# A change to a kernel

A Trainium2 kernel in Tile. Each change is traced through the code before it is run; then its result is given, and at the end why.

## The inputs

From the reference program:

~~~python
D_MODEL = 1024
BATCH = 1
SEQ = 512
DEPTH = 2
CHUNK = 64
Q_BLOCK = 128
CONV_DIM = D_MODEL // 2
CONV_WIDTH = 3
HG_HEADS = 4
HG_DK = 128
HG_DV = (D_MODEL // 2) // HG_HEADS
HG_FDIM = HG_HEADS * HG_DK
HG_WIDTH = HG_HEADS * HG_DV
SB_HEADS = 16
SB_HEAD_DIM = D_MODEL // SB_HEADS
SB_WIDTH = SB_HEADS * SB_HEAD_DIM
D_FF = 4 * D_MODEL
N_EVEN = (DEPTH + 1) // 2
N_ODD = DEPTH // 2
AB_IN = 3 * CONV_DIM + 2 * HG_FDIM + 2 * HG_WIDTH
AB_MIX = CONV_DIM + HG_WIDTH
AB_SPLITS = [CONV_DIM, 2 * CONV_DIM, 3 * CONV_DIM,
             3 * CONV_DIM + HG_FDIM, 3 * CONV_DIM + 2 * HG_FDIM,
             3 * CONV_DIM + 2 * HG_FDIM + HG_WIDTH]
EPS = 1e-6
kernel_name = "hybrid_chunk_causal_conv_hgrn2_stickbreak"
_drawn_inputs = setup_inputs
def setup_inputs(seed: int = 0) -> dict:
    key = jax.random.key(seed)
    ks = jax.random.split(key, 20)
    nrm = lambda k, shape, s: jax.random.normal(k, shape, jnp.float32) * s
    gain = lambda k, shape: 1.0 + 0.02 * jax.random.normal(k, shape, jnp.float32)
    return {
        "x": nrm(ks[0], (BATCH, SEQ, D_MODEL), 1.0),
        "c": nrm(ks[1], (BATCH, D_MODEL), 1.0),
        "ada_w": nrm(ks[2], (DEPTH, D_MODEL, 6 * D_MODEL), 0.5 * D_MODEL ** -0.5),
        "ada_b": nrm(ks[3], (DEPTH, 6 * D_MODEL), 0.02),
        "norm_mix": gain(ks[4], (DEPTH, D_MODEL)),
        "norm_mlp": gain(ks[5], (DEPTH, D_MODEL)),
        "w_in_ab": nrm(ks[6], (N_EVEN, D_MODEL, AB_IN), D_MODEL ** -0.5),
        "conv_w": nrm(ks[7], (N_EVEN, CONV_WIDTH, CONV_DIM), CONV_WIDTH ** -0.5),
        "hg_norm": gain(ks[8], (N_EVEN, HG_WIDTH)),
        "lb_logits": nrm(ks[9], (DEPTH + 1, HG_FDIM), 0.1),
        "w_out_ab": nrm(ks[10], (N_EVEN, AB_MIX, D_MODEL), AB_MIX ** -0.5),
        "w_qkv": nrm(ks[11], (N_ODD, D_MODEL, 3 * SB_WIDTH), D_MODEL ** -0.5),
        "q_norm": gain(ks[12], (N_ODD, SB_HEAD_DIM)),
        "k_norm": gain(ks[13], (N_ODD, SB_HEAD_DIM)),
        "w_out_c": nrm(ks[14], (N_ODD, SB_WIDTH, D_MODEL), SB_WIDTH ** -0.5),
        "mlp_w1": nrm(ks[15], (DEPTH, D_MODEL, D_FF), D_MODEL ** -0.5),
        "mlp_w2": nrm(ks[16], (DEPTH, D_FF, D_MODEL), D_FF ** -0.5),
    }
def setup_inputs(seed=0):
    import zlib
    import numpy as np
    out = dict(_drawn_inputs(seed))
    spreads = {}
    factors = {'norm_mix': 4.766,
     'norm_mlp': 25.162,
     'hg_norm': 178.758,
     'lb_logits': 7.009,
     'q_norm': 200.0,
     'k_norm': 200.0,
     'w_qkv': 8.0,
     'w_out_c': 8.0}
    for name, (base, spread) in spreads.items():
        noise = np.random.default_rng([zlib.crc32(name.encode()), seed]).standard_normal(out[name].shape)
        drawn = base * np.exp(spread * noise) if base else spread * noise
        out[name] = __import__('jax').numpy.asarray(drawn.astype(out[name].dtype))
    for name, factor in factors.items():
        out[name] = (out[name] * factor).astype(out[name].dtype)
    return out
~~~

## The kernel

This version passes the check below. Parts that the changes do not touch are left out, as marked.

~~~python
import heapq
import math
import numpy as np
import concourse.bass as bass
from concourse import mybir
F32 = mybir.dt.float32
F32R = mybir.dt.float32r
PAT = mybir.dt.bfloat16
BF16 = mybir.dt.bfloat16
I32 = mybir.dt.int32
U8 = mybir.dt.uint8
AF = mybir.ActivationFunctionType
ALU = mybir.AluOpType
PSUM = bass.MemoryType.PSUM
P = 128
T = 512
NT = 8
EPS = 1e-6
RK = -1024.0 / 27.0
RN = -2.0
S_NMIX, S_NMLP, S_ADAB, S_CONV, S_HGN, S_LB, S_QN, S_KN, S_END = 0, 16, 32, 128, 140, 144, 156, 157, 158
C_ID, C_O32, C_HS, C_SEL4, C_KEEP = 0, 128, 160, 192, 320
C_SEL, C_LVL, C_NEG, C_END = 320, 832, 1280, 1408
ORDER0 = "x0 x1 x2 x3 x4 x5 x6 x7 a0 b0 w0 a1 b1 w1 a2 b2 w2 a3 b3 w3 a4 b4 w4 a5 b5 w5 a6 b6 w6 a7 b7 w7"
NSQ, NHALF = 5, 1
SHIFT1, SCALE1, GATE1, SHIFT2, SCALE2, GATE2 = range(6)
def constants():
    c = np.zeros((P, C_END), np.float32)
    c[:, C_ID:C_ID + P] = np.eye(P)
    c[:, C_O32:C_O32 + 32] = 1.0 / 128
    for j in range(2):
        c[64 * j:64 * j + 64, C_HS + 16 * j:C_HS + 16 * j + 16] = 1.0 / 64
        c[j:4:2, C_SEL4 + 64 * j:C_SEL4 + 64 * j + 64] = 1.0
    for g in range(4):
        c[32 * g, C_SEL + g * P:C_SEL + g * P + 64] = 1.0
        c[32 * g + 16, C_SEL + g * P + 64:C_SEL + (g + 1) * P] = 1.0
    s = np.arange(P)[:, None]
    t = np.arange(P)[None, :]
    for i in range(7):
        m = 1 << i
        full = (s // (2 * m) == t // (2 * m)) & (s % (2 * m) < m)
        c[:, C_LVL + 64 * i:C_LVL + 64 * (i + 1)] = full[:, np.arange(P) % (2 * m) >= m]
    c[:, C_NEG:C_NEG + P] = np.where(t >= s, 1e30, 0.0)
    return c
class Handle:
    def __init__(self, ring=None, t=None):
        self.ring, self.t, self.root, self.birth = ring, t, self, None
        self.writer, self.readers, self.users, self.end = None, [], 0, 0.0
    def parts(self, n=2):
        return [Part(self) for _ in range(n)]
class Part:
    def __init__(self, root):
        self.root, self.writer, self.readers = root, None, []
    @property
    def t(self):
        return self.root.t
class Ring:
    def __init__(self, make, n):
        self.make, self.slots, self.at, self.gate = make, [None] * n, 0, None
    def new(self):
        return Handle(self)
class Op:
    def __init__(self, eng, dur, fn, prio, at, lat):
        self.eng, self.dur, self.fn, self.prio, self.ready, self.lat = eng, dur, fn, prio, at, lat
        self.succ, self.pending, self.handles, self.births, self.placed = [], 0, [], [], False
class Graph:
    LAT, SELF = 0.3, 0.07
    def __init__(self, **free):
        self.ops, self.free = [], free
    def op(self, eng, dur, fn, r=(), w=(), prio=1, at=-9.0, lat=None, after=()):
        o = Op(eng, dur, fn, prio, at, self.LAT if lat is None else lat)
        deps = list(after)
        for h in r:
            if h.writer is not None:
                deps.append(h.writer)
        for h in w:
            deps += h.readers
            if h.writer is not None:
                deps.append(h.writer)
            elif h.root.birth is not None:
                deps.append(h.root.birth)
            elif h.root.ring is not None:
                o.births.append(h.root)
                h.root.birth = o
# ... lines 85 to 94 left out
    def wait(self, o, deps):
        for d in dict.fromkeys(deps):
            if d is not o:
                d.succ.append(o)
                o.pending += 1
    def chain(self, ops):
        for a, b in zip(ops, ops[1:]):
            self.wait(b, [a])
    def start_of(self, o, free):
        t, taken = max(free, o.ready), {}
        for h in o.births:
# ... lines 106 to 108 left out
            taken[h.ring] = k + 1
            old = h.ring.slots[(h.ring.at + k) % len(h.ring.slots)]
            if old is not None:
                if old.users:
# ... lines 113 to 115 left out
    def run(self):
        free, cands, left = self.free, {}, len(self.ops)
        for i, o in enumerate(self.ops):
            o.seq = i
            if not o.pending:
                cands.setdefault(o.eng, []).append(o)
        while left:
            best = None
            for eng, os in cands.items():
                at = [(t, o) for o in os for t in [self.start_of(o, free.get(eng, 0.0))] if t is not None]
                if at:
                    t0 = min(t for t, o in at)
                    t, o = min(((t, o) for t, o in at if t <= t0 + 1e-6), key=lambda c: (c[1].prio, c[1].seq))
                    if best is None or t < best[0]:
                        best = t, o
            if best is None:
                raise RuntimeError("no op can be placed")
            t, o = best
            cands[o.eng].remove(o)
            for h in o.births:
                r = h.ring
                r.slots[r.at] = h
                h.t = r.make(r.at)
                r.at = (r.at + 1) % len(r.slots)
            o.fn()
            o.placed = True
            free[o.eng] = end = t + o.dur
            for h in o.handles:
                h.users -= 1
                h.end = max(h.end, end)
            for d in o.succ:
                d.ready = max(d.ready, end + (o.lat if d.eng != o.eng else self.SELF if o.eng != "PE" else 0.0))
                d.pending -= 1
                if not d.pending:
                    cands.setdefault(d.eng, []).append(d)
            left -= 1
def act_us(n, psum=False, column=False):
    return 0.094 + n * 0.000833 - 0.042 * psum + 0.093 * column
def dve_us(n):
    return 0.068 + n * 0.00104
def trunk(tc, x_d, c_d, rep_d, small_d, const_d, ada_d, ws_d, win_d, wv_d, woab_d, w1_d, w2_d, wqk_d, wvc_d, woc_d, out_d):
# ... lines 157 to 160 left out
    def pool(name, space=None, stack=es):
        kw = {} if space is None else {"space": space}
        return stack.enter_context(tc.tile_pool(name=name, bufs=1, reuse_waits="tile", **kw))
    base = pool("base")
    wp = pool("wp")
    x = [base.tile([P, T], F32, name=f"x{i}", tag=f"x{i}") for i in range(NT)]
    small = base.tile([P, S_END], F32, name="small")
    cons = base.tile([P, C_KEEP], F32, name="cons")
    modr = base.tile([P, 96], F32, name="modr")
    modc = base.tile([P, 96], F32, name="modc")
    gsc = base.tile([P, 32], F32, name="gsc")
    lb = base.tile([P, 12], F32, name="lb")
    sel = base.tile([P, 512], F32R, name="sel")
    idb = base.tile([P, P], BF16, name="idb")
    negb = base.tile([P, P], BF16, name="negb")
    lvl = base.tile([P, 7 * 64], U8, name="lvl")
    ident = cons[:, C_ID:C_ID + P]
    ones = base.tile([P, P], F32, name="ones")
    o32 = cons[:, C_O32:C_O32 + 32]
    hs = cons[:, C_HS:C_HS + 32]
    sel4 = base.tile([4, P], F32R, name="sel4")
    def halves():
        return (slice(0, 256), slice(256, 512))
    H = halves()
    L0, L1, L2, TN = 8.0, 3.0, 2.5, 2.0
    FULL = slice(0, 512)
    def raw_w(src):
        raw = wp.tile([P, 1024], F32, name="wraw", tag="raw", bufs=3)
        sync.dma_start(raw, src)
        return raw
    def split_w(raw):
        hi = wp.tile([P, 1024], F32R, name="whi", tag="whi", bufs=4)
        act.copy(hi, raw)
        lo = wp.tile([P, 1024], F32R, name="wlo", tag="wlo", bufs=4)
        dve.tensor_tensor(lo, raw, hi.bitcast(F32), op=ALU.subtract)
        return hi, lo
    def load_w(src):
        return split_w(raw_w(src))
    def mm3(ps, w, wc, h, hs, start, stop):
        whi, wlo = w[0][:, wc], w[1][:, wc]
        pe.matmul(ps, whi, h[0][:, hs], start=start, stop=False)
        pe.matmul(ps, whi, h[1][:, hs], start=False, stop=False)
        pe.matmul(ps, wlo, h[0][:, hs], start=False, stop=stop)
    def ks(k):
        return slice(k * P, (k + 1) * P)
    def split(t_, hi, lo, sl=FULL):
        act.copy(hi[:, sl], t_[:, sl])
        dve.tensor_tensor(lo[:, sl], t_[:, sl], hi[:, sl].bitcast(F32), op=ALU.subtract)
    def rsqrt(ms, m, c, y):
        dve.tensor_scalar(m, ms, EPS, None, op0=ALU.add)
        rsqrt_of(m, c, y)
    def rsqrt_of(m, c, y):
        dve.tensor_scalar(y.bitcast(I32), m.bitcast(I32), -0.5, 1597463007.0, op0=ALU.mult, op1=ALU.add)
        dve.tensor_tensor(c, y, y, op=ALU.mult)
        dve.tensor_tensor(c, c, m, op=ALU.mult)
        dve.scalar_tensor_tensor(c, c, -10.0 / 3, c, op0=ALU.add, op1=ALU.mult)
        dve.scalar_tensor_tensor(y, c, 5.0, y, op0=ALU.add, op1=ALU.mult)
        dve.tensor_tensor(c, y, y, op=ALU.mult)
        dve.tensor_tensor(c, c, m, op=ALU.mult)
        dve.scalar_tensor_tensor(y, c, -64.0 / 3, y, op0=ALU.add, op1=ALU.mult)
        return y
    LS = 2.0 ** -44
    eps_b = base.tile([P, 1], F32, name="eps_b")
    ls_b = base.tile([P, 1], F32, name="ls_b")
    def rsqrt_act(ms, a, y):
        act.activation(a, ms, AF.Ln, scale=LS, bias=eps_b)
        act.activation(y, a, AF.Exp, scale=-0.5, bias=ls_b)
        rsqrt_step(ms, a, y)
    def rsqrt_step(ms, a, y):
        dve.scalar_tensor_tensor(a, ms, EPS, y, op0=ALU.add, op1=ALU.mult)
        dve.tensor_tensor(a, a, y, op=ALU.mult)
        dve.scalar_tensor_tensor(y, a, -3.0, y, op0=ALU.add, op1=ALU.mult)
    def log_exp_tables():
        tc.keep_in_program_order(act.preload_act_table_set("natural_log_exp_and_others"))
    adap_s = ExitStack()
    adap = pool("adap", stack=adap_s)
    mx_s = ExitStack()
    mp = pool("mix", stack=mx_s)
    mps_s = ExitStack()
    mps = pool("mps", PSUM, mps_s)
    def acc():
        return mps.tile([P, T], F32, name="acc", tag="acc", bufs=4)
    def lv():
        return mps.tile([P, T], F32, name="lv", tag="lv", bufs=2)
    def misc():
        return mps.tile([P, T], F32, name="misc", tag="misc", bufs=2)
    sacc = [acc() for _ in range(4)] + [lv() for _ in range(2)]
    msp = [misc()[:, :256] for _ in range(2)]
    sacc += [misc() for _ in range(2)]
    cb = adap.tile([P, 1024], F32, name="cb")
    start_s = ExitStack()
    start_s.enter_context(tc.manual_schedule(engines={mybir.EngineType.PE, mybir.EngineType.DVE, mybir.EngineType.Activation,
                                                      mybir.EngineType.SP}))
    dve.memset(eps_b, LS * EPS)
    dve.memset(ls_b, 0.5 * math.log(LS))
    dve.memset(ones, 1.0 / 1024)
    log_exp_tables()
    c8 = mp.tile([8, P], F32, name="c8")
    s8 = mp.tile([8, P], F32, name="s8")
    rep8 = mp.tile([8, 1024], F32, name="rep8", tag="Ft")
    lg = [small[:, S_LB + 4 * r:S_LB + 4 * r + 4] for r in range(3)]
    mx, ex, rs = lb[:, 8:12], base.tile([P, 12], F32, name="lbe"), lb[:, 4:8]
    gain = adap.tile([P, 32], F32, name="gain")
    adb = adap.tile([P, 96], F32, name="adb")
    def prepare_columns():
        dve.tensor_scalar(gain, small[:, S_NMIX:S_NMIX + 32], 1.0 / RN, None, op0=ALU.mult)
        dve.tensor_copy(adb, small[:, S_ADAB:S_ADAB + 96])
        for l in range(2):
            for v in (SCALE1, SCALE2):
                c = adb[:, l * 48 + v * 8:l * 48 + v * 8 + 8]
                dve.tensor_scalar(c, c, 1.0, None, op0=ALU.add)
    def lower_bound():
        dve.tensor_tensor(mx, lg[0], lg[1], op=ALU.max)
        dve.tensor_tensor(mx, mx, lg[2], op=ALU.max)
        for r in range(3):
            dve.tensor_tensor(ex[:, 4 * r:4 * r + 4], lg[r], mx, op=ALU.subtract)
        act.activation(ex, ex, AF.Exp)
        dve.tensor_tensor(rs, ex[:, 0:4], ex[:, 4:8], op=ALU.add)
        dve.tensor_tensor(rs, rs, ex[:, 8:12], op=ALU.add)
        dve.reciprocal(rs, rs)
        dve.tensor_tensor(lb[:, 0:4], ex[:, 0:4], rs, op=ALU.mult)
        dve.tensor_scalar(lb[:, 4:8], lb[:, 0:4], -1.0, 1.0, op0=ALU.mult, op1=ALU.add)
    def late_constants():
        act.dma_start(cons, const_d[:, :C_KEEP])
        ctmp = [wp.tile([P, 1024], F32, name="ctmp", tag="raw", bufs=3) for _ in range(2)]
        act.dma_start(ctmp[0][:, :640], const_d[:, C_SEL:C_SEL + 640])
        act.dma_start(ctmp[1][:, :448], const_d[:, C_SEL + 640:C_END])
        act.copy(sel, ctmp[0][:, 0:512])
        act.copy(sel4, cons[0:4, C_SEL4:C_SEL4 + P])
        act.copy(lvl[:, 0:P], ctmp[0][:, 512:640])
        act.copy(lvl[:, P:7 * 64], ctmp[1][:, 0:320])
        act.copy(negb, ctmp[1][:, 320:448])
        act.copy(idb, ident)
    def ada_dot(l, v, f, raw):
        scr = adap.tile([P, 1024], BF16, name="ascr", tag="ascr", bufs=1)
        col = l * 48 + v * 8 + f
        dve.tensor_tensor_reduce(out=scr, in0=raw, in1=cb, scale=1.0, scalar=0.0, op0=ALU.mult, op1=ALU.add,
                                 accum_out=modr[:, col:col + 1])
    def ada_piece(l, v, f):
        ada_dot(l, v, f, raw_w(ada_d[l, v, f]))
    def ada_done(l, v, f0, f1):
        c0, c1 = l * 48 + v * 8 + f0, l * 48 + v * 8 + f1
        if v in (SCALE1, SCALE2):
            o = l * 16 + (0 if v == SCALE1 else 8)
            g = (8 if v == SCALE2 else 0) * 2 + l * 8
            o0, o1 = o + f0, o + f1
            dve.tensor_tensor(gsc[:, o0:o1], modr[:, c0:c1], adb[:, c0:c1], op=ALU.add)
            dve.tensor_tensor(gsc[:, o0:o1], gsc[:, o0:o1], gain[:, g + f0:g + f1], op=ALU.mult)
        else:
            dve.tensor_tensor(modc[:, c0:c1], modr[:, c0:c1], adb[:, c0:c1], op=ALU.add)
    def mcol(l, v, f):
        c = l * 48 + v * 8 + f
        return modc[:, c:c + 1]
# ... lines 314 to 318 left out
    def background(n):
        for _ in range(min(n, len(todo))):
            l, v, f = todo.pop(0)
            ada_piece(l, v, f)
            if f == 7:
                ada_done(l, v, 0, 8)
    hT = [None] * NT
    def new_h():
        for i in range(NT):
            hT[i] = (base.tile([P, T], F32R, name=f"hh{i}", tag=f"hh{i}"), base.tile([P, T], F32R, name=f"hl{i}", tag=f"hl{i}"))
    def h_tile(i, y, sl, l, which, ysl):
        t_ = base.tile([P, T], F32, name="nt", tag="nt", bufs=2)
        g = l * 16 + which * 8 + i
        sh = mcol(l, SHIFT1 if which == 0 else SHIFT2, i)
        dve.scalar_tensor_tensor(t_[:, sl], x[i][:, sl], gsc[:, g:g + 1], y[:, ysl], op0=ALU.mult, op1=ALU.mult)
        act.activation(hT[i][0][:, sl], t_[:, sl], AF.Identity, bias=sh)
        dve.scalar_tensor_tensor(hT[i][1][:, sl], t_[:, sl], sh, hT[i][0][:, sl].bitcast(F32), op0=ALU.add, op1=ALU.subtract)
    class Norm:
        def __init__(self, l, which, direct):
            self.l, self.which, self.direct = l, which, direct
            self.acc, self.begun, self.sq = None, set(), {}
        def add(self, o, sl):
            hs = [h for h in H if sl.start <= h.start < sl.stop]
            if o not in self.direct and not self.begun.intersection(h.start for h in hs):
                if self.acc is None:
                    self.acc = base.tile([P, T], F32, name="nss", tag="nss")
                self.begun.update(h.start for h in hs)
                act.activation(self.acc[:, sl], x[o][:, sl], AF.Square)
                return
            q = base.tile([P, T], F32, name="nsq", tag="nsq", bufs=2)
            act.activation(q[:, sl], x[o][:, sl], AF.Square)
            if o in self.direct:
                for h in hs:
# ... lines 352 to 354 left out
        def finish(self, ps, hf):
            sl = H[hf]
            parts = [self.acc] + [self.sq[o, sl.start] for o in self.direct]
            for i, q in enumerate(parts):
                pe.matmul(ps, ones, q[:, sl], start=(i == 0), stop=(i == len(parts) - 1))
            a = base.tile([P, 256], F32, name="na", tag="na")
            y = base.tile([P, 256], F32, name="ny", tag="ny", bufs=2)
            rsqrt_act(ps, a, y)
            for i in range(NT):
                h_tile(i, y, sl, self.l, self.which, slice(0, 256))
    def x_add(o, ps, sl, l, v):
        dve.scalar_tensor_tensor(x[o][:, sl], ps, mcol(l, v, o), x[o][:, sl], op0=ALU.mult, op1=ALU.add)
    new_h()
    def start():
        S = Graph(SP=1.65, ACT=1.9, DVE=0.95)
        H_ = Handle
        def on(eng, us, fn, r=(), w=(), prio=0, **kw):
            return S.op(eng, us, fn, r, w, prio, **kw)
        def on_dve(n, *a, **kw):
            return on("DVE", dve_us(n), *a, **kw)
        def on_act(n, *a, psum=False, column=False, **kw):
            return on("ACT", act_us(n, psum, column), *a, **kw)
        def load(us, tile_, src, h, eng=sync, **kw):
            return on("SP", us, lambda: eng.dma_start(tile_() if callable(tile_) else tile_, src), (), (h,), lat=0.95, **kw)
        hx, hc, hs8, hrep, hsm = [H_() for _ in range(NT)], H_(), H_(), H_(), H_()
        loads = []
        def load_x(i):
            loads.append(load(0.73, x[i], x_d[i], hx[i]))
        raws, whis, wlos = [Ring(lambda k, n=n, dt=dt, b=b: wp.tile([P, 1024], dt, name=n, tag=n, bufs=b), b)
                            for n, dt, b in (("raw", F32, 3), ("whi", F32R, 4), ("wlo", F32R, 4))]
        er = {v: Ring(lambda k, v=v: mp.tile([P, 1024], F32, name="eraw", tag=f"y{2 * k + (v == SHIFT1)}"), 2) for v in (SCALE1, SHIFT1)}
        nts = Ring(lambda k: base.tile([P, T], F32, name="nt", tag="nt", bufs=2), 2)
        ews, ws = {}, {}
        def load_e(v, f):
            h = ews[v, f] = er[v].new()
            loads.append(load(1.46, lambda: h.t, ada_d[0, v, f], h))
        def load_s(f, src=None):
            h = ws[f] = raws.new()
            loads.append(load(1.46, lambda: h.t, ws_d[f] if src is None else src, h))
        loads.append(load(0.5, c8, c_d, hc))
        loads.append(load(0.5, rep8, rep_d, hrep))
        loads.append(load(0.3, small, small_d, hsm, eng=act))
        for what in ORDER0.split():
            if what[0] == "x":
                load_x(int(what[1]))
            elif what[0] == "w":
                load_s(int(what[1]))
            else:
                load_e(SCALE1 if what[0] == "a" else SHIFT1, int(what[1]))
        load_s(8, wv_d[0])
        on_act(128, lambda: act.activation(s8, c8, AF.Exp, scale=-1.0), (hc,), (hs8,))
        on("DVE", 1.3, lambda: (dve.tensor_scalar(s8, s8, 1.0, None, op0=ALU.add), dve.reciprocal(s8, s8),
                                dve.tensor_tensor(s8, s8, c8, op=ALU.mult)), (hc,), (hs8,))
        hcb, hps = H_().parts(), [H_() for _ in range(8)]
        for j in range(2):
            on("PE", 1.72, lambda j=j: [pe.matmul(sacc[j][:, ks(k)], rep8[:, ks(4 * j + k)], s8, start=(k == 0), stop=(k == 3),
                                                  skip_group_check=True) for k in range(4)], (hs8, hrep), (hps[j],))
            on_dve(T, lambda j=j: dve.tensor_copy(cb[:, j * T:j * T + T], sacc[j]), (hps[j],), (hcb[j],))
        hcol = H_()
        on_dve(300, prepare_columns, (hsm,), (hcol,), 3)
        sqa, hsq = base.tile([P, T], F32, name="nss", tag="nss"), H_()
        sqs = Ring(lambda k: base.tile([P, T], F32, name="nsq", tag="nsq", bufs=2), 2)
        parts = [(sqa, hsq)]
        for i in range(NT):
            if i == 0:
                on_act(T, lambda: act.activation(sqa, x[0], AF.Square), (hx[0],), (hsq,))
            elif i < NSQ:
                q = sqs.new()
                on_act(T, lambda i=i, q=q: act.activation(q.t, x[i], AF.Square), (hx[i],), (q,))
                on_dve(T, lambda q=q: dve.tensor_tensor(sqa, sqa, q.t, op=ALU.add), (q, hsq), (hsq,))
            else:
                t_, q = mp.tile([P, 2, T], F32, name="sqt", tag=("F2", "Q2", "A", "Kt")[i - NSQ])[:, 0], H_()
                on_act(T, lambda i=i, t_=t_: act.activation(t_, x[i], AF.Square), (hx[i],), (q,))
                parts.append((t_, q))
        hm = [H_() for _ in range(2)]
        for n, (t_, q) in enumerate(parts):
            for hf, sl in enumerate(H):
                on("PE", 0.43, lambda n=n, t_=t_, hf=hf, sl=sl: pe.matmul(msp[hf], ones, t_[:, sl], start=(n == 0),
                                                                          stop=(n == len(parts) - 1)), (q,), (hm[hf],))
        a0 = mp.tile([P, T], F32, name="a0", tag="u0")
        y0 = mp.tile([P, 2, T], F32, name="y0", tag="Qt")[:, 0]
        ha, hy = [H_() for _ in range(2)], [H_() for _ in range(2)]
        for hf, sl in enumerate(H):
            on_act(256, lambda hf=hf, sl=sl: act.activation(a0[:, sl], msp[hf], AF.Ln, scale=LS, bias=eps_b), (hm[hf],), (ha[hf],),
                   psum=True, column=True)
            on_act(256, lambda sl=sl: act.activation(y0[:, sl], a0[:, sl], AF.Exp, scale=-0.5, bias=ls_b), (ha[hf],), (hy[hf],),
                   column=True)
            on_dve(1140, lambda hf=hf, sl=sl: rsqrt_step(msp[hf], a0[:, sl], y0[:, sl]), (hm[hf],), (ha[hf], hy[hf]))
        order = []
        for k in range(NT):
            hsc, hsh = H_(), H_()
            for v, h in ((SCALE1, hsc), (SHIFT1, hsh)):
                e = ews[v, k]
                on_dve(1024, lambda v=v, e=e, k=k: ada_dot(0, v, k, e.t), (e, *hcb), (h,), 1)
            on_dve(8, lambda k=k: dve.scalar_tensor_tensor(gsc[:, k:k + 1], modr[:, 8 + k:9 + k], adb[:, 8 + k:9 + k], gain[:, k:k + 1],
                                                           op0=ALU.add, op1=ALU.mult), (hcol,), (hsc,), 1)
            on_dve(8, lambda k=k: dve.tensor_tensor(modc[:, k:k + 1], modr[:, k:k + 1], adb[:, k:k + 1], op=ALU.add), (hcol,), (hsh,), 1)
            t_, hh_, hl_ = nts.new(), [H_() for _ in range(2)], [H_() for _ in range(2)]
            tp_ = t_.parts()
            cuts = [(hf, sl, (hf,)) for hf, sl in enumerate(H)] if k < NHALF else [(0, FULL, (0, 1))]
            for hf, sl, fs in cuts:
                n = sl.stop - sl.start
                on_dve(n + 54, lambda k=k, t_=t_, sl=sl: dve.scalar_tensor_tensor(
                    t_.t[:, sl], x[k][:, sl], gsc[:, k:k + 1], y0[:, sl], op0=ALU.mult, op1=ALU.mult),
                    (hx[k], hsc, *[hy[f] for f in fs]), [tp_[f] for f in fs], 0)
                on_act(n, lambda k=k, t_=t_, sl=sl: act.activation(hT[k][0][:, sl], t_.t[:, sl], AF.Identity, bias=modc[:, k:k + 1]),
                       (hsh, *[tp_[f] for f in fs]), [hh_[f] for f in fs], 0, column=True)
# ... lines 462 to 464 left out
            w = weights_of(S, on_act, on_dve, ws[k], whis.new(), wlos.new())
            for n, (wi, hi_) in enumerate(((0, 0), (1, 0), (0, 1))):
                h = hl_ if hi_ else hh_
                if k == NT - 1:
                    break
                for hf, sl, fs in cuts if not hi_ else [(0, FULL, (0, 1))]:
                    order.append(on("PE", 8 * 0.000417 * (sl.stop - sl.start), lambda k=k, wi=wi, hi_=hi_, sl=sl, w=w: [pe.matmul(
                        sacc[j][:, sl], w[wi].t[:, ks(j)], hT[k][hi_][:, sl], start=(k == 0 and wi == 0 and hi_ == 0 and sl.start == 0),
                        stop=False, skip_group_check=True) for j in range(8)], (w[wi], *[h[f] for f in fs]), hps, 1))
            else:
                continue
            for j in range(8):
                order.append(on("PE", 0.64, lambda k=k, j=j, w=w: [pe.matmul(
                    sacc[j], w[wi].t[:, ks(j)], hT[k][hi_], start=False, stop=(hi_ == 1), skip_group_check=True)
                    for wi, hi_ in ((0, 0), (1, 0), (0, 1))], (*w, *hh_, *hl_), (hps[j],), 1))
        wv0 = weights_of(S, on_act, on_dve, ws[8], whis.new(), wlos.new())
        S.chain(order)
        S.chain(loads)
        S.run()
        return wv0[0].t, wv0[1].t
    def weights_of(S, on_act, on_dve, raw, hi, lo):
        on_act(1024, lambda: act.copy(hi.t, raw.t), (raw,), (hi,), 1)
        on_dve(1024, lambda: dve.tensor_tensor(lo.t, raw.t, hi.t.bitcast(F32), op=ALU.subtract), (raw, hi), (lo,), 1)
        return hi, lo
# ... lines 489 to 492 left out
    order_s = ExitStack()
    order_s.enter_context(tc.manual_schedule(engines={mybir.EngineType.PE}))
    clk, heap, count = [0.0], [], [0]
    def later(delay, fn):
        count[0] += 1
        heapq.heappush(heap, (clk[0] + delay, count[0], fn))
    def run_due(t):
        clk[0] = max(clk[0], t)
        heapq.heappop(heap)[2]()
    def run(gen):
        for dt in gen:
            clk[0] += dt
            while heap and heap[0][0] <= clk[0]:
                run_due(0.0)
    def flush():
        while heap:
            run_due(heap[0][0])
    def steps(gen):
        def go():
            for d in gen:
                later(d, go)
                return
        go()
    Ft = mp.tile([P, 2, T], F32, name="Ft", tag="Ft")
    Qt = mp.tile([P, 2, T], F32, name="Qt", tag="Qt")
    silu = [None] * 4
    def do_hf(ps, F_, j, h):
        act.activation(F_[:, j], ps, AF.Sigmoid)
        dve.tensor_scalar(F_[:, j], F_[:, j], lb[:, 4 + h:5 + h], lb[:, h:h + 1], op0=ALU.mult, op1=ALU.add)
    def do_hg(ps, h):
        silu[h] = mp.tile([P, T], F32, name=f"silu{h}", tag=f"silu{h}")
        act.activation(silu[h], ps, AF.Sigmoid)
        dve.tensor_tensor(silu[h], ps, silu[h], op=ALU.mult)
    act.copy(Qt[:, 0], sacc[0])
    dve.tensor_copy(Qt[:, 1], sacc[1])
    for j in range(2):
        do_hf(sacc[2 + j], Ft, j, j)
    F2 = mp.tile([P, 2, T], F32, name="F2", tag="F2")
    Q2 = mp.tile([P, 2, T], F32, name="Q2", tag="Q2")
    for j in range(2):
        do_hf(sacc[4 + j], F2, j, 2 + j)
    for j in range(2):
        act.copy(Q2[:, j], sacc[6 + j])
    vt = [mp.tile([P, T], F32, name=f"vt{t}", tag=f"vt{t}") for t in range(4)]
    def v_g():
# ... lines 538 to 554 left out
    def lin(i, use, *args):
        ps = acc()
        w = load_w(win_d[i])
        for k in range(NT):
            mm3(ps, w, ks(k), hT[k], FULL, k == 0, k == NT - 1)
            yield 0.64
        use(ps, *args)
    osb = [None] * 4
    def hgrn_pair(hp, F_, Q_):
        K_ = mp.tile([P, 2, T], F32, name="Kt", tag="Kt")
# ... lines 565 to 568 left out
        A = mp.tile([P, 2, T], F32, name="A", tag="A")
        A2 = [mp.tile([P, 768], F32, name=f"A2{j}", tag=f"A2{j}") for j in range(2)]
# ... lines 571 to 578 left out
        def level(i, m):
            ps = lv()
            for j in range(2):
                for c in range(4):
                    qs = Q_[:, j, ks(c)].rearrange("p (n two m) -> p n two m", two=2, m=m)[:, :, 1, :]
                    o_ = ps[:, (4 * j + c) * 64:(4 * j + c + 1) * 64].rearrange("p (n m) -> p n m", m=m)
                    pe.matmul(o_, K_[:, j, ks(c)], qs, start=True, stop=True)
            mask = lvl[:, 64 * i:64 * (i + 1)].rearrange("p (n m) -> p n m", m=m)
            av = A.rearrange("p a (c n two m) -> p (a c) n two m", c=4, two=2, m=m)[:, :, :, 1, :]
            pv = ps.rearrange("p (a n m) -> p a n m", a=8, m=m)
            dve.copy_predicated(av, mask.unsqueeze(1).broadcast_to([P, 8, 64 // m, m]), pv)
            clk[0] += 1.7
# ... lines 591 to 595 left out
        for i in range(1, 9):
# ... lines 597 to 603 left out
            if i < 8:
                nt = mp.tile([P, n], F32, name=f"T{n}", tag=f"T{n}")
# ... lines 606 to 624 left out
        for j in range(2):
# ... lines 626 to 633 left out
            for c in range(2):
                seq.append((po[:, 256:512], vh[c], A2[j][:, 256 + c * 256:512 + c * 256]))
            for n_, (o_, l_, r_) in enumerate(seq):
                pe.matmul(o_, l_, r_, start=(n_ == 0), stop=(n_ == len(seq) - 1), skip_group_check=True)
            osb[h] = mp.tile([P, T], F32, name=f"osb{h}", tag=f"osb{h}")
            act.copy(osb[h], po)
            clk[0] += 2.1
        steps(o_norm() if hp else hgrn_pair(1, F2, Q2))
    y = [None] * NT
    def o_norm():
        yield 2.0
        rows = misc()
        for h in range(4):
            q = base.tile([P, T], F32, name="nsq", tag="nsq", bufs=2)
            act.activation(q, osb[h], AF.Square)
            pe.matmul(rows[32 * h:32 * h + 32], o32, q, start=True, stop=True)
            clk[0] += 0.2
            yield 0.8
        mc = mp.tile([P, 2, T], F32, name="mc", tag="Kt")
        e = mp.tile([P, 2, T], F32, name="e", tag="Ft")[:, 0]
        rsqrt(rows, mc[:, 0], mc[:, 1], e)
        ehl = mp.tile([P, 2, T], F32R, name="ehl", tag="Qt")
        split(e, ehl[:, 0], ehl[:, 1])
        yield 12.0
        for h in range(4):
# ... lines 659 to 662 left out
            hgn = base.tile([P, 1], F32, name=f"hgn{h}")
            dve.tensor_scalar(hgn, small[:, S_HGN + h:S_HGN + h + 1], 1.0 / RK, None, op0=ALU.mult)
            dve.scalar_tensor_tensor(osb[h], osb[h], hgn, bc, op0=ALU.mult, op1=ALU.mult)
            dve.tensor_tensor(osb[h], osb[h], silu[h], op=ALU.mult)
            yh = mp.tile([P, T], F32R, name="ybh", tag=f"vt{h}")
            if h == 0:
                yl01 = mp.tile([P, 2, T], F32R, name="ybl", tag="A")
            yl = yl01[:, h] if h < 2 else mp.tile([P, T], F32R, name="ybl", tag=f"A2{h - 2}")
# ... lines 671 to 679 left out
    def conv(i):
        p3 = []
        for r in range(3):
            yield from lin(4 + 3 * i + r, p3.append)
            background(1)
            if r == 0:
                cv = mp.tile([P, T], F32, name="cv", tag="cv", bufs=2)
                act.copy(cv, p3[0])
            elif r == 1:
                u = mp.tile([P, T + 2], F32, name="u", tag="u")
                pool_e.memset(u[:, 0:2], 0.0)
                dve.tensor_tensor(u[:, 2:T + 2], p3[1], cv, op=ALU.mult)
                cw = [small[:, S_CONV + 4 * r + i:S_CONV + 4 * r + i + 1] for r in range(3)]
                dve.tensor_scalar(cv, u[:, 2:T + 2], cw[2], None, op0=ALU.mult)
                dve.scalar_tensor_tensor(cv, u[:, 1:T + 1], cw[1], cv, op0=ALU.mult, op1=ALU.add)
                dve.scalar_tensor_tensor(cv, u[:, 0:T], cw[0], cv, op0=ALU.mult, op1=ALU.add)
        dve.tensor_tensor(cv, p3[2], cv, op=ALU.mult)
        yy = mp.tile([P, 2, T], F32R, name="yy", tag=f"y{i}")
# ... lines 698 to 705 left out
    nrm = Norm(0, 1, (5, 6, 7))
    order = (4, 5, 6, 7, 0, 1, 2, 3)
    def proj(os, w, sl):
        ps = [acc()[:, :sl.stop - sl.start] for _ in os]
        for part in (order[:4], order[4:]):
            for i, o in enumerate(os):
                for k in part:
                    mm3(ps[i], w[i], ks(k), y[k], sl, k == order[0], k == order[-1])
                    yield 0.00125 * (sl.stop - sl.start)
        for i, o in enumerate(os):
            x_add(o, ps[i], sl, 0, GATE1)
            nrm.add(o, sl)
# ... lines 718 to 720 left out
    for hf in range(2):
# ... lines 722 to 731 left out
    def acc(n=T):
        bank[0] += 1
        b = (bank[0] - 1) % 8
        return pp.tile([P, T], F32, name=f"b{b}", tag=f"b{b}")[:, :n]
    def mlp(l, last, hp, head):
        hid = [None] * 16
        def relu2(j, ps):
            hid[j] = (hp.tile([P, T], F32R, name="hidh", tag=f"hidh{j}"), hp.tile([P, T], F32R, name="hidl", tag=f"hidl{j}"))
            r = hp.tile([P, T], F32, name="relu", tag="relu", bufs=2)
            act.activation(r, ps, AF.Relu)
            s_ = hp.tile([P, T], F32, name="relu2", tag="relu2", bufs=2)
            act.activation(s_, r, AF.Square)
            split(s_, *hid[j])
        nrm = Norm(1, 0, (5, 6, 7)) if not last else None
# ... lines 746 to 783 left out
    def mlp_head(l, nin, hp):
        w = [load_w(w1_d[l, j]) for j in range(3)]
        later(TN, lambda: nin.finish(acc(256), 1))
        hid = [(hp.tile([P, T], F32R, name="hidh", tag=f"hidh{j}"), hp.tile([P, T], F32R, name="hidl", tag=f"hidl{j}"))
               for j in range(3)]
        def head(hf):
            ps = [acc(256) for _ in range(3)]
            for k in range(NT):
                for j in range(3):
                    mm3(ps[j], w[j], ks(k), hT[k], H[hf], k == 0, k == NT - 1)
                yield 0.96
            for j in range(3):
                r = hp.tile([P, T], F32, name="relu", tag="relu", bufs=2)
                act.activation(r[:, :256], ps[j], AF.Relu)
                s_ = hp.tile([P, T], F32, name="relu2", tag="relu2", bufs=2)
                act.activation(s_[:, H[hf]], r[:, :256], AF.Square)
                split(s_, *hid[j], H[hf])
        run(head(0))
# ... lines 802 to 809 left out
    order_s.close()
    order_s.enter_context(tc.manual_schedule(engines={mybir.EngineType.PE, mybir.EngineType.DVE, mybir.EngineType.Activation,
                                                      mybir.EngineType.SP}))
    at_s, ap = ExitStack(), None
    G = Graph(SP=-9.0)
    def ring(where, shape, dt, name, n=1):
        return Ring(lambda k: (where() if callable(where) else where).tile(shape, dt, name=name, tag=name, bufs=n), n)
    def bank_ring(bs):
        r = Ring(lambda k: pp.tile([P, T], F32, name=f"b{bs[k]}", tag=f"b{bs[k]}"), len(bs))
        for k, b in enumerate(bs):
            if b in banks:
                r.slots[k] = tail[banks[b]]
        return r
# ... lines 823 to 830 left out
    def in_ap(shape, dt, name, n=1):
        r = ring(lambda: ap, shape, dt, name, n)
        ap_rings.append(r)
        return r
# ... lines 835 to 843 left out
    def h_parts(tiles):
        ps = [(hi.parts(), lo.parts()) for hi, lo in tiles]
        return [[(hi[hf], lo[hf]) for hi, lo in ps] for hf in range(2)]
    hh = h_parts([[Handle(t=t_) for t_ in hl] for hl in hT])
    def on_act(n, fn, r, w, prio=1, psum=False, column=False, **kw):
        return G.op("ACT", act_us(n, psum, column), fn, r, w, prio, **kw)
    def on_dve(n, fn, r, w, prio=1, **kw):
        return G.op("DVE", dve_us(n), fn, r, w, prio, **kw)
    def on_pe(dur, fn, r, w, prio=0, **kw):
        return G.op("PE", dur, fn, r, w, prio, **kw)
    kg = base.tile([P, 1], F32, name="kg")
    dve.tensor_scalar(kg, small[:, S_QN:S_QN + 1], 0.125 / (RK * RK), None, op0=ALU.mult)
    dve.tensor_tensor(kg, kg, small[:, S_KN:S_KN + 1], op=ALU.mult)
    UNITS = ((1, 0), (2,), (3,))
    def spans_of(i):
        spans, off = [], 0
        for b in UNITS[i]:
            spans.append((b, off, P * (b + 1)))
            off += P * (b + 1)
        return spans, off
    pats = []
    def open_attention():
# ... lines 866 to 869 left out
        pat, at = ap.tile([P, 2560], PAT, name="pat"), 0
# ... lines 871 to 879 left out
    loads = []
    def weights(src):
        raw, hi, lo = raws.new(), whis.new(), wlos.new()
        loads.append(G.op("SP", 1.5, lambda: sync.dma_start(raw.t, src), (), (raw,), 1, lat=2.1))
        on_act(1024, lambda: act.copy(hi.t, raw.t), (raw,), (hi,), 1)
        on_dve(1024, lambda: dve.tensor_tensor(lo.t, raw.t, hi.t.bitcast(F32), op=ALU.subtract), (raw, hi), (lo,), 1)
        return hi, lo
    def mm3h(ps, cut, w, wc, hs_, hs, start, stop, n, **kw):
        h = hs_[0]
        def fn():
            mm3(cut(ps.t), (w[0].t, w[1].t), wc, (h[0].t, h[1].t), hs, start, stop)
        return on_pe(3 * (n * 0.000417 + 0.002), fn, w + tuple(a for h_ in hs_ for a in h_), (ps,), 1, **kw)
    class NormTasks:
        def __init__(self, direct, acc=None, begun=()):
            self.direct, self.acc, self.sq, self.begun = direct, (acc or ring(base, [P, T], F32, "nss").new()).parts(), {}, set(begun)
        def add(self, o, hf):
            sl, acc = H[hf], self.acc[hf]
            if o in self.direct or hf in self.begun:
                q = nsqs.new()
                on_act(256, lambda: act.activation(q.t[:, sl], x[o][:, sl], AF.Square), (xh[o, hf],), (q,), 0)
                if o in self.direct:
                    self.sq[o, hf] = q
                else:
                    on_dve(256, lambda: dve.tensor_tensor(acc.t[:, sl], acc.t[:, sl], q.t[:, sl], op=ALU.add), (q, acc), (acc,), 0)
                return
            self.begun.add(hf)
            on_act(256, lambda: act.activation(acc.t[:, sl], x[o][:, sl], AF.Square), (xh[o, hf],), (acc,), 0)
    def finish(parts, hf, l, which, table, at=-9.0):
        sl, ps, a, y = H[hf], miscs.new(), nass.new(), nys.new()
        for i, q in enumerate(parts):
# ... lines 910 to 926 left out
    QQ, KK, kraw, sqs, rq, oT, vs = {}, {}, {}, {}, {}, {}, {}
# ... lines 928 to 942 left out
    def k_evict(p, ps, cut, sl):
        n = sl.stop - sl.start
        if sl.start == 0:
            kraw[p] = kraws.new()
        sq = sqs[p, 1, sl.start] = nsqs.new()
        on_act(n, lambda: act.copy(kraw[p].t[:, sl], cut(ps.t)), (ps,), (kraw[p],), 0, psum=True)
        on_act(n, lambda: act.activation(sq.t[:, sl], cut(ps.t), AF.Square), (ps,), (sq,), 0, psum=True)
# ... lines 950 to 953 left out
        sl, n = slice(P * bs[0], P * bs[-1] + P), P * len(bs)
# ... lines 955 to 958 left out
        def flip():
            for b in bs:
                pe.transpose(col.t[:, 64 * b:64 * b + 64], row.t[64:, ks(b)], ident[64:, 64:])
# ... lines 962 to 966 left out
    def qk_norm(p):
# ... lines 968 to 975 left out
        def flip():
            for b in range(4):
                pe.transpose(tr.t[0:4, ks(b)], yt.t[:, 4 * b:4 * b + 4].bitcast(F32), ident)
# ... lines 979 to 983 left out
        for j in range(2):
            me, other = slice(64 * j, 64 * j + 64), slice(64 - 64 * j, 128 - 64 * j)
            K_ = stks.new()
# ... lines 987 to 993 left out
        z, om, be = [zts.new() for _ in range(2)], oms.new(), bes.new()
        K_, Q_, y, ny = KK[p], QQ[p], rq[p][2], rq[p][3]
        def logits(j):
            for b, off, n in spans:
                zz, kk = z[j].t[:, off:off + max(256, n)], K_[j].t[:, :max(256, n)]
                pe.matmul(zz, Q_[j].t[:, 0, ks(b)], kk, start=(off == 0), stop=False, skip_group_check=True)
                pe.matmul(zz, Q_[j].t[:, 1, ks(b)], kk, start=False, stop=False, skip_group_check=True)
                pe.matmul(z[j].t[:, off + P * b:off + n], idb, negb, start=False, stop=True, skip_group_check=True)
# ... lines 1002 to 1014 left out
    def unit_t(om, be, i):
        spans, nn = spans_of(i)
        for j in range(2):
            tp = zts.new()
            def flip(j=j, tp=tp):
                for b, off, n in spans:
                    for c in range(b + 1):
                        o_ = off + P * c
                        pe.transpose(tp.t[:, o_:o_ + P], be.t[:, j * nn + o_:j * nn + o_ + P], ident)
            on_pe(nn * 0.0009, flip, (be,), (tp,), 0)
            on_act(nn, lambda j=j, tp=tp: act.copy(om.t[:, j * nn:(j + 1) * nn], tp.t[:, :nn]), (tp,), (om,), 2, psum=True)
# ... lines 1026 to 1032 left out
        def products():
            first = [True, True]
            for b, off, n in spans:
                for c in range(b + 1):
                    for j in range(2):
                        orow = slice(64 * j, 64 * j + 64)
                        hcol = slice((vh + j) * 64, (vh + j + 1) * 64)
                        w0 = j * nn + off + P * c
                        pe.matmul(po.t[orow, P * b - t0:P * (b + 1) - t0], v.t[:, c, hcol], om.t[:, w0:w0 + P],
                                  start=first[j], stop=(c == b), skip_group_check=True)
                        first[j] = False
# ... lines 1044 to 1048 left out
    def qk_stream(p):
        ops = []
        for s in range(2):
            w, ps = weights(wqk_d[p, s]), accs.new()
            ops += [mm3h(ps, whole, w, ks(k), (hh[0][k], hh[1][k]), FULL, k == 0, k == NT - 1, T) for k in range(NT)]
            (k_evict if s else q_evict)(p, ps, whole, FULL)
        mean_squares(p, (0, 1, 2, 3), 0)
        qk_norm(p)
        return ops
# ... lines 1058 to 1065 left out
                    def fn(t=t, t2=t2, tt=tt, k=k, ps=ps):
                        o_ = ps.t[:, tt * 256:(tt + 1) * 256]
                        wc = slice((k % 4) * 256, (k % 4 + 1) * 256)
                        h_, l_ = [a.t[:, ks(t)] for a in h[t2][k]]
                        wh, wl = w[k // 4][0].t[:, wc], w[k // 4][1].t[:, wc]
                        pe.matmul(o_, h_, wh, start=(k == 0 and tt == 0), stop=False, skip_group_check=True)
                        pe.matmul(o_, h_, wl, start=False, stop=False, skip_group_check=True)
                        pe.matmul(o_, l_, wh, start=False, stop=(k == NT - 1), skip_group_check=True)
# ... lines 1074 to 1077 left out
    PARTS = ((0, 1), (2, 3, 4), (5, 6, 7))
    def wout(part, hf, w, norm=None):
        pairs, sl, ops = PARTS[part], FULL if hf is None else H[hf], []
# ... lines 1081 to 1093 left out
    def by_half(hf, n):
        return [(k, s) for k in range(NT) for s in range(n)] if hf == 0 else [(k, s) for s in range(n) for k in range(NT)]
    nt_ = NormTasks(nin.direct, Handle(t=nin.acc), range(2))
    hid = [tuple(Handle(t=t_) for t_ in hl) for hl in hk_t]
    order = []
    for hf in range(2):
# ... lines 1100 to 1109 left out
    for hf in range(2):
# ... lines 1111 to 1119 left out
    def units(*pairs):
        for p in pairs:
            for i in range(3):
                om, be = unit_z(p, i)
                unit_t(om, be, i)
                unit_a(om, p, i)
    def streams(names):
        for s_ in names.split():
            order.extend((v_stream if s_[0] == "v" else qk_stream)(int(s_[1])))
# ... lines 1129 to 1139 left out
    for hf in range(2):
# ... lines 1141 to 1146 left out
    def open_mlp():
        nonlocal h1
        at_s.close()
        h1 = pool("mlp1", stack=m_s1)
    used = [o for o in G.ops if any(h.ring in ap_rings for h in o.handles)]
    gate = G.op("HOST", 0.0, open_mlp, after=used)
    def in_h1(dt, name, n=1):
        r = ring(lambda: h1, [P, T], dt, name, n)
        r.gate = gate
        return r
# ... lines 1157 to 1159 left out
    for hf, sl in enumerate(H):
# ... lines 1161 to 1177 left out
    for hf in range(2):
# ... lines 1179 to 1186 left out
def _tiles(w, kt=8):
    k, m = w.shape
    return np.ascontiguousarray(w.reshape(k // P, P, m // P, P).transpose(2, 1, 0, 3).reshape(m // P, P, k))
def layout(i):
    f = {n: np.asarray(a) for n, a in i.items()}
    A = {}
# ... lines 1193 to 1203 left out
    sm[:, S_QN] = np.tile(f["q_norm"].reshape(64), 2)
    sm[:, S_KN] = np.tile(f["k_norm"].reshape(64), 2)
# ... lines 1206 to 1213 left out
    order = [24, 25, 26, 27]
# ... lines 1215 to 1219 left out
    A["w1"] = np.stack([_tiles(f["mlp_w1"][l]) for l in range(2)])
    w2 = f["mlp_w2"].reshape(2, 2, 2, 8, P, 8, P)
# ... lines 1222 to 1231 left out
def kernel(**inputs):
# ... lines 1233 to 1235 left out
    A = layout(inputs)
    nc = _bacc.Bacc("TRN2", target_bir_lowering=False, num_devices=1)
    arrays, args = {}, []
    for name, a in A.items():
        arrays[f"in_{name}"] = a
        args.append(nc.dram_tensor(f"in_{name}", a.shape, F32, kind="ExternalInput").ap())
    out = nc.dram_tensor("out_y", (NT, P, T), F32, kind="ExternalOutput").ap()
# ... lines 1243 to 1248 left out
~~~

## The check

Each version is built for the chip and then run in the instruction-level simulator with its race detector on. The run must end, and the outputs must be finite and agree with the reference within bounds. A version can fail by a data race, a semaphore race, a deadlock, NaN or inf, wrong values, a read of memory that it has not written, or a refusal by the build. The simulator fills memory that was never written with NaN and refuses most reads of bytes that still belong to an earlier tile. Tile gives a tile its slot at its first write; tiles of one tag take their slots in the order in which the code first writes them, while other ready work may be reordered; a deadlock over slots is found when the kernel is built. The race detector takes semaphore waits and drains, with what follows from them, as order. Queue order serves between TensorE's matmuls and transposes, except in the row-tile case below; on another engine it does not order a compute instruction's write after an earlier compute instruction's read, whatever the distance. It also counts as data races, when nothing orders them, two engines on one PSUM bank and 32-partition quadrant, reads included; two matmuls from different row tiles of one tiling mode into one bank and quadrant; and two Pool instructions in which different Q7 cores both read or both write the same 16 partitions, the cores being counted from each operand's start partition. A wait on an engine's compute instruction covers its earlier compute instructions. Most reads of SBUF or PSUM bytes last written under another tensor's name are refused, padding included.

## Change 1, to the kernel above

~~~diff
--- before.py
+++ after.py
@@ -21,8 +21,8 @@
 S_NMIX, S_NMLP, S_ADAB, S_CONV, S_HGN, S_LB, S_QN, S_KN, S_END = 0, 16, 32, 128, 140, 144, 156, 157, 158
 C_ID, C_O32, C_HS, C_SEL4, C_KEEP = 0, 128, 160, 192, 320
 C_SEL, C_LVL, C_NEG, C_END = 320, 832, 1280, 1408
-ORDER0 = "x0 x1 x2 x3 x4 x5 x6 x7 a0 b0 w0 a1 b1 w1 a2 b2 w2 a3 b3 w3 a4 b4 w4 a5 b5 w5 a6 b6 w6 a7 b7 w7"
-NSQ, NHALF = 5, 1
+ORDER0 = "x0 c x1 s x2 x3 x4 x5 x6 x7 a0 b0 w0 a1 b1 w1 a2 b2 w2 a3 b3 w3 a4 b4 w4 a5 b5 w5 a6 b6 w6 a7 b7 w7"
+NSQ, NHALF, WARM = 6, 1, [1.0 + 0.43 * i for i in range(9)] + [8.0, 8.5, 12.5, 13.0, 13.5]
 SHIFT1, SCALE1, GATE1, SHIFT2, SCALE2, GATE2 = range(6)
 def constants():
     c = np.zeros((P, C_END), np.float32)
@@ -254,6 +254,8 @@
     dve.memset(eps_b, LS * EPS)
     dve.memset(ls_b, 0.5 * math.log(LS))
     dve.memset(ones, 1.0 / 1024)
+    zeros = mp.tile([P, T], BF16, name="zeros")
+    dve.memset(zeros, 0.0)
     log_exp_tables()
     c8 = mp.tile([8, P], F32, name="c8")
     s8 = mp.tile([8, P], F32, name="s8")
@@ -281,7 +283,6 @@
         dve.tensor_tensor(lb[:, 0:4], ex[:, 0:4], rs, op=ALU.mult)
         dve.tensor_scalar(lb[:, 4:8], lb[:, 0:4], -1.0, 1.0, op0=ALU.mult, op1=ALU.add)
     def late_constants():
-        act.dma_start(cons, const_d[:, :C_KEEP])
         ctmp = [wp.tile([P, 1024], F32, name="ctmp", tag="raw", bufs=3) for _ in range(2)]
         act.dma_start(ctmp[0][:, :640], const_d[:, C_SEL:C_SEL + 640])
         act.dma_start(ctmp[1][:, :448], const_d[:, C_SEL + 640:C_END])
@@ -391,18 +392,22 @@
         def load_s(f, src=None):
             h = ws[f] = raws.new()
             loads.append(load(1.46, lambda: h.t, ws_d[f] if src is None else src, h))
-        loads.append(load(0.5, c8, c_d, hc))
-        loads.append(load(0.5, rep8, rep_d, hrep))
-        loads.append(load(0.3, small, small_d, hsm, eng=act))
         for what in ORDER0.split():
-            if what[0] == "x":
+            if what == "c":
+                loads.append(load(0.5, c8, c_d, hc))
+                loads.append(load(0.5, rep8, rep_d, hrep))
+            elif what == "s":
+                loads.append(load(0.3, small, small_d, hsm))
+            elif what[0] == "x":
                 load_x(int(what[1]))
             elif what[0] == "w":
                 load_s(int(what[1]))
             else:
                 load_e(SCALE1 if what[0] == "a" else SHIFT1, int(what[1]))
         load_s(8, wv_d[0])
-        on_act(128, lambda: act.activation(s8, c8, AF.Exp, scale=-1.0), (hc,), (hs8,))
+        loads.append(load(0.46, cons, const_d[:, :C_KEEP], H_()))
+        order = [on("PE", 0.43, lambda: pe.matmul(sacc[5], zeros[:, :P], zeros, start=True, stop=True), (), (), 9, at=t) for t in WARM]
+        on_act(128, lambda: act.activation(s8, c8, AF.Exp, scale=-1.0), (hc,), (hs8,), -1)
         on("DVE", 1.3, lambda: (dve.tensor_scalar(s8, s8, 1.0, None, op0=ALU.add), dve.reciprocal(s8, s8),
                                 dve.tensor_tensor(s8, s8, c8, op=ALU.mult)), (hc,), (hs8,))
         hcb, hps = H_().parts(), [H_() for _ in range(8)]
@@ -412,24 +417,26 @@
             on_dve(T, lambda j=j: dve.tensor_copy(cb[:, j * T:j * T + T], sacc[j]), (hps[j],), (hcb[j],))
         hcol = H_()
         on_dve(300, prepare_columns, (hsm,), (hcol,), 3)
-        sqa, hsq = base.tile([P, T], F32, name="nss", tag="nss"), H_()
+        sqa = base.tile([P, T], F32, name="nss", tag="nss")
+        hsq = H_(t=sqa)
         sqs = Ring(lambda k: base.tile([P, T], F32, name="nsq", tag="nsq", bufs=2), 2)
-        parts = [(sqa, hsq)]
+        sq_tags = Ring(lambda k: mp.tile([P, 2, T], F32, name="sqt", tag=("F2", "Q2", "A", "Kt")[k])[:, 0], 4)
+        parts = [hsq]
         for i in range(NT):
             if i == 0:
                 on_act(T, lambda: act.activation(sqa, x[0], AF.Square), (hx[0],), (hsq,))
             elif i < NSQ:
-                q = sqs.new()
+                q = sq_tags.new()
                 on_act(T, lambda i=i, q=q: act.activation(q.t, x[i], AF.Square), (hx[i],), (q,))
                 on_dve(T, lambda q=q: dve.tensor_tensor(sqa, sqa, q.t, op=ALU.add), (q, hsq), (hsq,))
             else:
-                t_, q = mp.tile([P, 2, T], F32, name="sqt", tag=("F2", "Q2", "A", "Kt")[i - NSQ])[:, 0], H_()
-                on_act(T, lambda i=i, t_=t_: act.activation(t_, x[i], AF.Square), (hx[i],), (q,))
-                parts.append((t_, q))
+                q = sqs.new()
+                on_act(T, lambda i=i, q=q: act.activation(q.t, x[i], AF.Square), (hx[i],), (q,))
+                parts.append(q)
         hm = [H_() for _ in range(2)]
-        for n, (t_, q) in enumerate(parts):
+        for n, q in enumerate(parts):
             for hf, sl in enumerate(H):
-                on("PE", 0.43, lambda n=n, t_=t_, hf=hf, sl=sl: pe.matmul(msp[hf], ones, t_[:, sl], start=(n == 0),
+                on("PE", 0.43, lambda n=n, q=q, hf=hf, sl=sl: pe.matmul(msp[hf], ones, q.t[:, sl], start=(n == 0),
                                                                           stop=(n == len(parts) - 1)), (q,), (hm[hf],))
         a0 = mp.tile([P, T], F32, name="a0", tag="u0")
         y0 = mp.tile([P, 2, T], F32, name="y0", tag="Qt")[:, 0]
@@ -440,7 +447,6 @@
             on_act(256, lambda sl=sl: act.activation(y0[:, sl], a0[:, sl], AF.Exp, scale=-0.5, bias=ls_b), (ha[hf],), (hy[hf],),
                    column=True)
             on_dve(1140, lambda hf=hf, sl=sl: rsqrt_step(msp[hf], a0[:, sl], y0[:, sl]), (hm[hf],), (ha[hf], hy[hf]))
-        order = []
         for k in range(NT):
             hsc, hsh = H_(), H_()
             for v, h in ((SCALE1, hsc), (SHIFT1, hsh)):
~~~

### Trace

1. The diff in order.
 - `ORDER0` gains the tokens `c` and `s`; `NSQ` goes from 5 to 6; a list `WARM` of 14 times is added.
 - `zeros`, a [128, 512] BF16 tile in `mp` under its own tag, is written by a DVE memset.
 - `late_constants` loses the DMA into `cons`.
 - The loads of `c8`, `rep8` and `small` move behind x0 or x1, and `small` moves from the ACT queue to SP.
 - `cons` is loaded at the end of `loads`.
 - 14 matmuls go into `sacc[5]` at the head of `order`; the Exp of `c8` gets priority -1.
 - The squares move to `sq_tags` (tags F2, Q2, A, Kt) for i=1..5 and to `sqs` (tag nsq) for i=6,7.
 - `parts` holds handles, and the later `order = []` is gone.

2. Token parsing. "c" and "s" are compared whole before the `what[0]` tests, so neither reaches `int(what[1])`. Every x, a, b and w token still appears once. All loads are chained, so SP issues x0, c8, rep8, x1, small, x2 and so on. Could a consumer now read early? `hc`, `hrep` and `hsm` are created before the loop, and each `load` lists its handle as written. The Exp lists `hc`, the first matmuls `hs8` and `hrep`, and `prepare_columns` lists `hsm`. The writer is recorded before each reader is built.

3. `zeros`: who writes it before the PE reads it? `dve.memset(zeros, 0.0)` stands before `start()`, covers all 512 columns, and Tile adds the DVE-to-PE wait. `zeros[:, :P]` is a 128x128 stationary operand and `zeros` a 128x512 moving one, both BF16 in SBUF. The output is F32 and exactly one 2 KiB bank. All are legal, and `idb`/`negb` are already multiplied as BF16.

4. Space for `zeros` is 1024 bytes per partition. Printed tiles give about 69,428 bytes in `base`, 45,056 in `wp`, 6,656 in `adap` and about 80,900 in `mp`, roughly 202,000 against about 208 KiB. The `T{n}` tiles and other tiles in the omitted lines of `hgrn_pair` and `v_g` have sizes not shown, so the total cannot be formed. The new `sqt` tiles use tags whose later tiles are the same [P, 2, T] F32, so they add nothing. The 1 KiB remains a small open risk.

5. Do the warm matmuls spoil the real sum in `sacc[5]`? They have `r=()` and `w=()`, so `hps[5]` does not know them. But `order` starts with the 14 and the real products are appended, and `S.chain(order)` makes each wait for its predecessor. The first real product into j=5 is k=0, wi=0, hi_=0, first half, with `start=True`. On this chip that clears the written bits over the entire bank, so columns 0..255 are overwritten. The second half has `start=False` and finds clear bits, so it overwrites too. From then on it accumulates. The zeros leave no trace, and clear-then-overwrite would be right for any contents; the Trainium skill states this under the PSUM bank's zero region. Both writers are TensorE with full row groups, so queue order serves.

6. Slots of tag `lv`. `sacc[4]` and `sacc[5]` are the two tiles of bufs=2. Now `sacc[5]` is first written before `sacc[4]`, so their banks may swap. Could this block? Both fit at once, and both are freed by the two `do_hf(sacc[4 + j], ...)`, which are emitted ahead of the level matmuls in `hgrn_pair` and do not depend on a later `lv()`. No cycle appears. The `misc` and `acc` tags keep their order: `msp` first, then `sacc[6]` and `sacc[7]`, which the warm-ups do not touch.

7. Can the scheduler get stuck on the chain? Warm ops have no inputs; the first gets ready=1.0 and the last at least 13.5. They have priority 9, so a PE op ready at the same time goes first. The mean-square matmuls and `cb` matmuls are outside the chain. No warm op waits for a load, so the chain always advances. `at` is only the model's clock; the emitted code has no delay. Passing `9, at=t` matches `on(eng, us, fn, r, w, prio, **kw)`.

8. Squares, i=1..5. `sq_tags` has four slots: i=1 F2, i=2 Q2, i=3 A, i=4 Kt, i=5 F2 again. Does i=5 overwrite x1's square before its add? `start_of` looks up the old handle and tests `old.users`; part of that body is left out, but Tile orders it too: the fifth is a new tile of tag F2 with bufs=1, so its first write waits for the first tile's readers. For the build not to deadlock, the add of i=1 must come earlier on DVE than anything waiting for i=5. That add depends only on q1 and `hsq`, and the add of i=5 follows it through `hsq`. The waits run forward.

9. i=6 and 7 take the two `nsq` slots, and later `nsq` tiles come after the PE reads. `parts` is [hsq, q6, q7], three trips per half: n=0 starts, n=2 stops. `q.t` is evaluated when the PE op runs, after birth; `hsq` now has `t=sqa`, so `hsq.t[:, sl]` is valid. The read of `hsq` is registered after the add of i=5, so it waits for the last add. All eight squares are counted: x0..x5 in `sqa`, x6 and x7 directly. Matmuls into one `hm[hf]` stay ordered by its writer.

10. Handle and tag reuse afterwards. F2, Q2, A and Kt are new tiles later (`F2`, `Q2`, `A`, `K_`), each first written under its own name, and their slots release after DVE adds. No reader of `sqt` remains.

11. `cons`: the DMA is now `load(0.46, cons, const_d[:, :C_KEEP], H_())` on SP, with the same 320 columns. Its throwaway handle orders nothing in the graph, so who orders `act.copy(sel4, cons...)` and `act.copy(idb, ident)`? Tile does, provided the read is traced after the load. The call of `late_constants` is not printed; its definition before `start` does not place it. No printed line inside `start` calls it, and lines 489 to 492 after it are left out. Other printed uses, `o32` in `o_norm` and `ident` in attention, come after `start`.

12. Exp with priority -1: `on_act(128, fn, (hc,), (hs8,), -1)` puts -1 in `prio`. It only changes placement among ready ACT ops; `hs8` still orders Exp, DVE and PE.

13. Weighing. No step reaches a failure. The riskiest access is the untracked write of `sacc[5]`, closed by `S.chain(order)` together with `start=(k == 0 and wi == 0 and hi_ == 0 and sl.start == 0)`. Residual risks are the unseen call place of `late_constants` and the unseen space total. The forecast is a pass.

Verdict before the run: it passes the check (chance of passing: 88 in 100).

### Result

The version passed the check.

## Why change 1 passed

A near version deadlocked:

~~~text
DeadlockException: Deadlock detected!
Tile u_1481 (needed by I-1482, InstMemset from kernel.py::696) is waiting for a slot of tag 'u' (without tag= or offset=, a tile's tag is its name) of pool 'mix' (bufs=1); all of that tag's slots are held by u_1278.
Tile misc_99 (needed by I-216, InstMatmult from kernel.py::438) is waiting for a slot of tag 'misc' (without tag= or offset=, a tile's tag is its name) of pool 'mps' (bufs=2); all of that tag's slots are held by misc_101, misc_98.
Tile eraw_344 (needed by I-345, InstDMACopy from kernel.py::379) is waiting for a slot of tag 'y2' of pool 'mix' (bufs=1); all of that tag's slots are held by eraw_236.
[cut]
~~~

From that version to this one (the hunks that bear on the fault; 2 others are left out):

~~~diff
--- before.py
+++ after.py
@@ -407,7 +407,6 @@
         load_s(8, wv_d[0])
         loads.append(load(0.46, cons, const_d[:, :C_KEEP], H_()))
-        for i in range(WARM):
-            on("PE", 0.22, lambda: pe.matmul(sacc[7], zeros[:, :P], zeros, start=True, stop=True), (), (), 9, at=1.0)
-        on_act(128, lambda: act.activation(s8, c8, AF.Exp, scale=-1.0), (hc,), (hs8,))
+        order = [on("PE", 0.43, lambda: pe.matmul(sacc[5], zeros[:, :P], zeros, start=True, stop=True), (), (), 9, at=t) for t in WARM]
+        on_act(128, lambda: act.activation(s8, c8, AF.Exp, scale=-1.0), (hc,), (hs8,), -1)
         on("DVE", 1.3, lambda: (dve.tensor_scalar(s8, s8, 1.0, None, op0=ALU.add), dve.reciprocal(s8, s8),
                                 dve.tensor_tensor(s8, s8, c8, op=ALU.mult)), (hc,), (hs8,))
@@ -447,5 +448,4 @@
                    column=True)
             on_dve(1140, lambda hf=hf, sl=sl: rsqrt_step(msp[hf], a0[:, sl], y0[:, sl]), (hm[hf],), (ha[hf], hy[hf]))
-        order = []
         for k in range(NT):
             hsc, hsh = H_(), H_()
~~~

The easiest place to break was the choice of bank for the zero matmuls, because they now make the first write to their tile. The code creates four tiles of tag `misc` with `bufs=2`: the two in `msp`, then `sacc[6]` and `sacc[7]`. Tile grants a slot at the first write. `pe.matmul(sacc[5], zeros[:, :P], zeros, start=True, stop=True)` touches tag `lv`, whose two slots serve only `sacc[4]` and `sacc[5]` at this stage. `msp` therefore still gets both `misc` slots first.

The near version wrote `sacc[7]`. The message shows `misc_99`, needed by I-216 (InstMatmult), waiting while `misc_101` and `misc_98` hold the slots. By creation order these are likely `msp[1]`, `sacc[7]` and `msp[0]`. `sacc[7]` is freed only after its real sums, which need `y0` and so both halves of `msp`. `msp[0]` cannot finish either, since the `ones` matmuls alternate halves on PE. The waits on `u` and `y2` are likely consequences.

The values survive because `order` starts with the warm-ups, `S.chain(order)` puts the products behind them, and the first product has `start=True`. The PSUM rule of the Trainium skill then makes both halves overwrite.

On a chip. No chip run of this version is shown, and a pass in the simulator leaves that open.

The trace in hindsight. The forecast was right. Step 6 decided it: the `misc` tags "keep their order", with `msp` first, and the warm-ups stay out of that tag; step 5 settled the stale-data question. Step 4's sums recount to 69,428, 45,056 and 6,656 bytes, with about 80,900 in `mp` before `zeros`. Step 4's total and step 11's place of `late_constants` rested on left-out lines; the passing build and run close both for this version. Step 8 partly rested on left-out lines of `start_of`.

To carry over. When filler matmuls are added to a tile that is written later anyway, check its tag: the filler becomes the first write and takes the slot, and if tiles of that tag that must finish before it can be freed no longer all get slots, the build can deadlock.
